# A change to a kernel

A Trainium2 kernel in raw Bass. Each change is traced through the code before it is run; then its result is given, and at the end why.

## The inputs

From the reference program:

~~~python
D_MODEL = 1024
BATCH = 1
SEQ = 128
DEPTH = 1
DEC_BATCH = 1
DEC_SEQ = 512
PAST_LEN = 128
GRID_W = 64
D_RNN = 1024
RNN_HEADS = 16
RNN_HB = D_RNN // RNN_HEADS
CONV_W = 4
RG_C = 8.0
D_POOL = 512
POOL_WINDOWS = (2, 4, 8, 16)
POOL_GROUPS = 4
POOL_GW = D_POOL // POOL_GROUPS
D_IN = 2 * D_RNN + D_POOL + 2 * D_MODEL
PEER_HEADS = 8
PEER_DKEY = 256
PEER_DHALF = PEER_DKEY // 2
N_KEYS = 128
N_EXPERTS = N_KEYS * N_KEYS
PEER_TOPK = 16
PEER_BLOCK = 128
EPS = 1e-6
POS_BASE = 10000.0
kernel_name = 'hybrid_rglru_pool_peer_flow_step'
_drawn_inputs = setup_inputs
def setup_inputs(seed: int = 0) -> dict:
    key = jax.random.key(seed)
    ks = jax.random.split(key, 32)
    f32 = jnp.float32
    def nrm(k, shape, scale):
        return jax.random.normal(k, shape, f32) * scale
    a8 = jax.random.uniform(ks[14], (DEPTH, 2, D_RNN), f32, 0.9, 0.999)
    sig = a8 ** (1.0 / RG_C)
    rg_lambda = jnp.log(sig) - jnp.log1p(-sig)
    return {
        'x_prompt': nrm(ks[0], (BATCH, SEQ, D_MODEL), 1.0),
        'x_sample': nrm(ks[1], (DEC_BATCH, DEC_SEQ, D_MODEL), 1.0),
        'state_rglru': nrm(ks[2], (DEC_BATCH, DEPTH, 2, D_RNN), 0.5),
        'c': nrm(ks[3], (DEC_BATCH, D_MODEL), 1.0),
        'c_ctx': nrm(ks[4], (D_MODEL,), 1.0),
        'norm1_g': 1.0 + nrm(ks[5], (DEPTH, D_MODEL), 0.02),
        'norm2_g': 1.0 + nrm(ks[6], (DEPTH, D_MODEL), 0.02),
        'w_mod': nrm(ks[7], (DEPTH, D_MODEL, 6 * D_MODEL), D_MODEL ** -0.5),
        'b_mod': nrm(ks[8], (DEPTH, 6 * D_MODEL), 0.01),
        'w_in': nrm(ks[9], (DEPTH, D_MODEL, D_IN), D_MODEL ** -0.5),
        'conv_w': nrm(ks[10], (DEPTH, CONV_W, D_RNN), CONV_W ** -0.5),
        'conv_b': nrm(ks[11], (DEPTH, D_RNN), 0.01),
        'rg_wa': nrm(ks[12], (DEPTH, 2, RNN_HEADS, RNN_HB, RNN_HB), RNN_HB ** -0.5),
        'rg_ba': nrm(ks[13], (DEPTH, 2, D_RNN), 0.01),
        'rg_wx': nrm(ks[15], (DEPTH, 2, RNN_HEADS, RNN_HB, RNN_HB), RNN_HB ** -0.5),
        'rg_bx': nrm(ks[16], (DEPTH, 2, D_RNN), 0.01),
        'rg_lambda': rg_lambda,
        'w_up_rnn': nrm(ks[17], (DEPTH, D_RNN, D_MODEL), D_RNN ** -0.5),
        'pool_w': nrm(ks[18], (DEPTH, POOL_GROUPS, POOL_GW, POOL_GW), POOL_GW ** -0.5),
        'pool_b': nrm(ks[19], (DEPTH, D_POOL), 0.01),
        'pool_scale': 1.0 + nrm(ks[20], (DEPTH, D_POOL), 0.02),
        'w_up_pool': nrm(ks[21], (DEPTH, D_POOL, D_MODEL), D_POOL ** -0.5),
        'w_o': nrm(ks[22], (DEPTH, D_MODEL, D_MODEL), D_MODEL ** -0.5),
        'peer_wq': nrm(ks[23], (DEPTH, D_MODEL, PEER_HEADS * PEER_DKEY), D_MODEL ** -0.5),
        'peer_keys': nrm(ks[24], (DEPTH, PEER_HEADS, 2, N_KEYS, PEER_DHALF), PEER_DHALF ** -0.5),
        'peer_u': nrm(ks[25], (DEPTH, N_EXPERTS, D_MODEL), D_MODEL ** -0.5),
        'peer_v': nrm(ks[26], (DEPTH, N_EXPERTS, D_MODEL), 1.0),
        'final_g': 1.0 + nrm(ks[27], (D_MODEL,), 0.02),
    }
def setup_inputs(seed=0):
    import zlib
    import numpy as np
    out = dict(_drawn_inputs(seed))
    spreads = {}
    factors = {'rg_ba': 32.162,
     'rg_bx': 16.334,
     'pool_b': 4.361,
     'pool_scale': 3.482,
     'final_g': 29.426,
     'conv_b': 2.73}
    for name, (base, spread) in spreads.items():
        noise = np.random.default_rng([zlib.crc32(name.encode()), seed]).standard_normal(out[name].shape)
        drawn = base * np.exp(spread * noise) if base else spread * noise
        out[name] = __import__('jax').numpy.asarray(drawn.astype(out[name].dtype))
    for name, factor in factors.items():
        out[name] = (out[name] * factor).astype(out[name].dtype)
    return out
~~~

## The kernel

This version passes the check below. Parts that the changes do not touch are left out, as marked.

~~~python
import concourse.bass as bass
from concourse import mybir
D = 1024
KC = D // 128
TA, TB = 128, 512
T = TA + TB
HALF = T // 2
NT = T // 128
HEADS, TOPK, NKEY = 8, 16, 128
SLOTS = HEADS * TOPK
EPS = 1e-6
RAW, SPL, SBANKS = 4, 2, 2
GAP = 3
W = TA + GAP + TB + 1
WH = W // 2
PADX = 16
PW = PADX + TA + PADX + TB + PADX
BIG = -3.0e38
UR, VR = 8, 4
KS = 32
TD = TB - KS
# ... lines 22 to 28 stand in the diff
    0, 8, 16, 64, 96, 104, 120, 136, 152, 156, 160, 168, 184)
NB = 112
NE = 128
B_U, B_V = NB, NB + NE
def products():
    out = [("xp", 0), ("yr", 0), ("xp", 1), ("yr", 1), ("xp", 2), ("gb", 0), ("xp", 3), ("gb", 1), ("xr", 0), ("xr", 1)]
    for m in range(KC):
        out += beside(m)
    out += [("ga", m) for m in range(2, 6)]
    for m in range(KC):
        out.append(("upr", m))
        if m + 6 < KC:
            out.append(("ga", m + 6))
    return out + [("wo", m) for m in range(KC)] + [("wq", m) for m in range(16)]
def beside(m):
    if m == 0:
        return [("xr", 2), ("ga", 0), ("ga", 1), ("upp", 0)]
    if m < 6:
        return [("xr", m + 2), ("yr", m + 1), ("gb", m + 1), ("upp", m)]
    return [("yr", 7), ("gb", 7)] if m == 6 else [("upp", 6), ("upp", 7)]
def after(name, m):
    if name == "ga":
        return [14 + m] if m >= 2 else []
    if name == "upr":
        return [22 + m]
    if name == "wo":
        return [30 + 2 * m, 31 + 2 * m] if m < 2 else [32 + m]
    return []
def stream():
    out = [("mod", m) for m in range(RAW)]
    for name, m in products():
        out.append((name, m))
        out += [("mod", n) for n in after(name, m)]
        if (name, m) == ("wq", 1):
            out += [("mod", 40 + n) for n in range(8)]
    return out
G = {p: n for n, p in enumerate(products())}
POS = {p: n for n, p in enumerate(stream())}
def dram_block(name, m):
    if name == "mod":
# ... lines 69 to 82 left out
class Chain:
# ... lines 84 to 96 left out
    def wait(self):
        if isinstance(self.base, int):
# ... lines 99 to 104 left out
def build(nc, xT, posT, cT, vecs_d, iota_d, invc_d, gw_d, pw_d, keys_d, wblk, ublk, u_tab, v_tab, ident_d, iota128_d, gel_d, gate_d, yT, st_out):
# ... lines 106 to 121 left out
    rowsX = sb("rowsX", [128, UR - VR, D])
# ... lines 123 to 132 left out
    vecs = sb("vecs", [128, V_END])
# ... lines 134 to 194 left out
    i16 = sb("i16", [128, 3, 2, SLOTS], u32)
# ... lines 196 to 198 left out
    i1b = sb("i1b", [128, 2, SLOTS // 2], bf16)
    ab = sb("ab", [128, 2, SLOTS // 2], u32)
    abf = sb("abf", [128, 2, SLOTS // 2])
    CI = sb("CI", [128, 3, SLOTS], u32)
    oh = sb("oh", [128, 2, SLOTS // 2 * TOPK], bf16)
# ... lines 204 to 206 left out
    keysel = sb("keysel", [128, 2, NT * SLOTS])
    SC = sb("SC", [128, NT * SLOTS])
    SC2 = sb("SC2", [128, NG - SLOTS])
    htok = sb("htok", [128, D])
    htok2 = sb("htok2", [128, D])
    gel = sb("gel", [128, 2, TD])
    den = sb("den", [128, NT * HEADS])
    E = sb("E", [128, NG], u32)
    Eg = sb("Eg", [128, 2, 12], u32)
    actv = sb("actv", [128, NG])
    wgt = sb("wgt", [128, NG])
    rows = sb("rows", [128, VR, D])
# ... lines 219 to 223 left out
    acc, acc2 = htok, htok2
# ... lines 225 to 229 left out
    def row(n):
        return rows[:, n, :] if n < VR else rowsX[:, n - VR, :]
    names = ("x_ld x_pk x_up c_ld pos_ld small_ld keys_ld x_sv x_re tb_ready x_ready ones_ready csig_ready c_ready sq_done sq_used ms_ready std_ready norm_t "
             "hF_ready hi_ready lo_ready prod_done xpp_ready pooled_ready poolmm_done py_ready sp_e sp_ready "
             "conv_done gates_done sig_done gates_act dir_done a_ready merged_ready score_done S_ready "
             "head_done scm_ready exp_ready tr_done htok_ready e_ready row_free act_ready gel_ready acc_ready "
# ... lines 236 to 247 left out
    row_ld = [sem(f"row_ld{j}") for j in range(UR)]
    block = nc.Block().__enter__()
    crow = gygb[0:2, :, :].rearrange("p k t -> p (k t)")[:, 0:16 * 128]
    def col(j):
        return vecs[:, j:j + 1]
    def vcol(j, n=1):
        return vecs[:, ds(j, n)]
# ... lines 255 to 273 left out
    def _(sp_):
        sp_.dma_start(cvec[:, :], cT).then_inc(s["c_ld"], 16)
        sp_.dma_start(vecs[:, :], vecs_d).then_inc(s["c_ld"], 16)
# ... lines 277 to 305 left out
        with sp_.Fori(0, NE // RAW) as i:
# ... lines 307 to 310 left out
        def value_block(i, j):
            sp_.wait_ge(raw_used[j], i + B_V // RAW - 1)
            sp_.dma_start(raw[:, j, :], v_tab[ds(i * (RAW * 128) + j * 128, 128), :]).then_inc(raw_ld[j], 16)
# ... lines 314 to 316 left out
        def gate_rows(i, half, n):
            sp_.dma_start(gates4[half][:, :, :, :].rearrange("p c n t -> p c (n t)"),
                          gate_out[0:6, :, ds(i * 8 + n, 4), :].rearrange("c p n t -> p c (n t)")).then_inc(gt_ld[half], 16)
        sp_.wait_ge(s["row_free"], NG + UR)
# ... lines 321 to 337 left out
        def eight_blocks(i):
            for half in range(2):
                sp_.wait_ge(s["wf_ready"], i * 8 + (half * 4 - 4))
                gate_rows(i, half, 4 * half)
                for j in range(RAW):
                    value_block(i * 2 + half, j)
                    sp_.wait_ge(s["wf_ready"], i * 8 + (half * 4 + j - 3))
                    gate_block(i * 2 + half, j)
        with sp_.Fori(1, NE // 16) as i:
            eight_blocks(i)
        sp_.wait_ge(s["x_pk"], 16)
        sp_.dma_start(x2[:, :, :], x_park).then_inc(s["x_up"], 16)
        with sp_.Fori(NE // 16, NE // 8) as i:
            eight_blocks(i)
        sp_.wait_ge(s["st_ready"], 1)
        sp_.dma_start(st_out, stfin[:, :, :]).then_inc(s["st_st"], 16)
        sp_.wait_ge(s["y_ready"], KC)
        sp_.dma_start(yT, hs[:, :, :]).then_inc(s["y_st"], 16)
        sp_.wait_ge(s["st_st"], 16)
        sp_.wait_ge(s["y_st"], 16)
    @block.gpsimd
    def _(pool):
        def high_of(name, m):
            g, n = G[name, m], POS[name, m]
            pool.wait_ge(raw_ld[n % RAW], n // RAW * 16 + 16)
            pool.tensor_copy(wHi[:, g % 2, :], raw[:, n % RAW, :]).then_inc(s["hi_first"], 1)
        def low_of(name, m):
            g, r, kk = G[name, m], POS[name, m] % RAW, 512 if name == "upp" else D
            if g < 2:
                pool.wait_ge(s["hi_first"], g + 1)
            else:
                pool.wait_ge(s["w_hi"], g + 1)
            pool.tensor_tensor(wLo[:, g % 2, 0:kk], raw[:, r, 0:kk], wHi[:, g % 2, 0:kk].bitcast(f32),
                               ALU.subtract).then_inc(raw_used[r], 1)
        def low(i, per, n):
            pool.wait_ge(s["w_hi"], i * per + (P_U + n + 1))
            pool.tensor_tensor(wLo[:, n % 2, :], raw[:, n % 4, :], wHi[:, n % 2, :].bitcast(f32),
                               ALU.subtract).then_inc(raw_used[n % 4], 1)
        for name, m in products():
            if G[name, m] < 2:
                high_of(name, m)
            low_of(name, m)
        def indices(i, per, col, buf, at, n, count, last=True):
            pool.tensor_copy(Eg[:, buf, at:at + n], E[:, ds(col, n)]).then_inc(s["eg_ready"], 1)
            if last:
                hold(pool, s["eg_ready"], i * per + count, s["pool_held"])
        def gather(i, per, free, n, buf, at, tab):
            hold(pool, s["row_free"], i * per + free, s["pool_held"])
# ... lines 386 to 421 stand in the diff
            return t2[:, k, h * HALF:(h + 1) * HALF]
        def product(name, m, hi, lo, kk=KC, settled=None):
            g = G[name, m]
            used(pe, name, m)
            if g >= 2:
                pe.wait_ge(psum_free[g % 2], g // 2)
            for k in range(kk):
                st = (k == 0)
                if settled is not None:
                    pe.wait_ge(s["lo_ready"], settled + k + 1)
                for a, (w_, xs) in enumerate(((wHi, (hi, lo)), (wLo, (hi,)))):
                    for b, x_ in enumerate(xs):
                        for h in range(2):
                            last = nc.tensor.matmul(P[g % 2][:, h, 0:HALF], w_[:, g % 2, k * 128:(k + 1) * 128],
                                                    cols(x_, k, h), start=(st and a == 0 and b == 0),
                                                    stop=(k == kk - 1 and a == 1))
            last.then_inc(s["prod_done"], 1)
        def norm_sum(n):
            pe.wait_ge(s["sq_used"], (n + 1) * KC)
            for h in range(2):
                last = nc.tensor.matmul(P[2][:, h, 0:HALF], ones[:, :], rstd[:, h * HALF:(h + 1) * HALF],
                                        start=True, stop=True)
            last.then_inc(s["sum_done"], 1)
        def modulation(m):
            n = POS["mod", m]
            pe.wait_ge(raw_ld[n % RAW], n // RAW * 16 + 16)
            for k in range(KC):
                last = nc.tensor.matmul(P[3][:, MODB(m), MODC + m * 2:MODC + m * 2 + 2], raw[:, n % RAW, k * 128:(k + 1) * 128],
                                        cvec[:, 2 * k:2 * k + 2], start=(k == 0), stop=(k == KC - 1))
            last.then_inc(raw_used[n % RAW], 1)
        def pool_matmul(m):
            pe.wait_ge(s["pooled_ready"], m + 1)
            if m > 0:
                pe.wait_ge(s["py_ready"], m)
            for h in range(2):
                last = nc.tensor.matmul(P[2][:, h, 0:HALF], poolw[:, m, :], pooled[:, h * HALF:(h + 1) * HALF],
                                        start=True, stop=True)
            last.then_inc(s["poolmm_done"], 1)
        def modulation_rows(r):
            if r < 2:
# ... lines 462 to 479 left out
        for half in range(2):
            pe.wait_ge(s["crow_ready"], half + 1)
            for m in range(8 * half, 8 * half + 8):
# ... lines 483 to 559 left out
                c0, c1 = ((0, TA), (TA, C0))[n]
                last = nc.tensor.transpose(P[2 + n][0:c1 - c0, k // 4, (k % 4) * 128:(k % 4 + 1) * 128],
                                           hs[:, k, c0:c1], ident[:, :])
            last.then_inc(s["tr_done"], 1)
        product("wq", 0, hHi, hLo, settled=S_H2)
        token_rows(0)
        for i in range(4):
            for j in range(4):
                if i * 4 + j < 15:
                    product("wq", i * 4 + j + 1, hHi, hLo)
                if i * 4 + j == 0:
                    token_rows(1)
                scores(i, j)
        pe.wait_ge(psum_free[0], N_PAIR)
        def expert_scores(i, n0, j):
            pe.wait_ge(raw_used[j], i + (B_U + n0) // 4)
            pe.wait_ge(s["gel_free"], i * 4 + (n0 + j + 1))
            for k in range(KC):
                for a, (w_, xs) in enumerate(((wHi, (hHi, hLo)), (wLo, (hHi,)))):
                    for b, x_ in enumerate(xs):
                        last = nc.tensor.matmul(P[0][:, j % 2, 0:TD], w_[:, j % 2, k * 128:(k + 1) * 128],
                                                x_[:, k, C0:T], start=(k == 0 and a == 0 and b == 0),
                                                stop=(k == KC - 1 and a == 1))
            last.then_inc(s["prod_done"], 1)
        with pe.Fori(0, U1 // 4 - 1) as i:
            for j in range(4):
                expert_scores(i, 0, j)
        pe.wait_ge(s["sm_ready"], 1)
        for t in range(4):
            for dst, src in ((P[1][:, 0, :], keysel[:, 0, :]), (P[1][:, 1, :], keysel[:, 1, :]), (P[3][:, 0, :], SC)):
                last = nc.tensor.transpose(dst[:, t * 128:(t + 1) * 128], src[:, (t + 1) * 128:(t + 2) * 128],
                                           ident[:, :])
        last.then_inc(s["tr2_done"], 1)
        for j in range(4):
            expert_scores(U1 // 4 - 1, 0, j)
        def gates_of(i, j):
            for q in range(2):
                pe.wait_ge(s["oh_ready"], i * 8 + (j * 2 + q + 1))
                pe.wait_ge(s["bank_free"], i * 8 + (j * 2 + q + 1))
                for n in range(4):
# ... lines 600 to 609 stand in the diff
            for k in ((4, 5, 6, 7, 2, 3, 0, 1) if first else range(KC)):
                if first and k == 2:
                    pe.wait_ge(s["bank_free"], 2 + 2 * U2)
                if first and k == 0:
                    pe.wait_ge(s["gel_free"], 2 + NE)
                for a, (w_, xs) in enumerate(((wHi, (wfHi, wfLo)), (wLo, (wfHi,)))):
                    for b, x_ in enumerate(xs):
                        last = nc.tensor.matmul(P[k // 2][:, k % 2, 0:TD], w_[:, j % 2, k * 128:(k + 1) * 128],
                                                x_[j % 2][:, :], start=(first and a == 0 and b == 0),
                                                stop=(final and a == 1))
            last.then_inc(s["prod_done"], 1)
        for j in range(4):
            values(0, j, first=(j == 0))
        with pe.Fori(1, NE // 4 - 1) as i:
            for j in range(4):
                values(i, j)
        for j in range(4):
            values(NE // 4 - 1, j, final=(j == 3))
        pe.wait_ge(s["acc_ready"], 1)
        pe.wait_ge(s["x3_ready"], 1)
        for k in range(KC):
            last = nc.tensor.transpose(P[0][:, k // 4, (k % 4) * 128:(k % 4 + 1) * 128],
                                       acc[:, k * 128:(k + 1) * 128], ident[:, :])
        pe.wait_ge(s["same_ready"], 1)
        for k in range(KC):
            last = nc.tensor.matmul(P[1][:, 0, k * KS:(k + 1) * KS], acc2[:, k * 128:(k + 1) * 128], same[:, :],
                                    start=True, stop=True)
        last.then_inc(s["accT_done"], 1)
        norm_sum(2)
    @block.scalar
    def _(act):
        def actf(out, in_, f, **kw):
            return nc.scalar.activation(out, in_, f, **kw)
        def squares(n):
            for k in range(KC):
                c = n * KC + k
                if n == 1:
                    split(G["wo", k] + 2)
                    evicted(act, "wo", k)
                if c >= 2:
# ... lines 650 to 662 left out
        def his(n0, n, dst, src, ready, r0):
            with act.Fori(0, n) as k:
                act.wait_ge(ready, k + (r0 + 1))
                actf(dst[:, ds(k, 1), :], src[:, ds(k, 1), :], ACT.Copy).then_inc(s["hi_ready"], 1)
        def normed(n, scl, sh0):
            act.wait_ge(s["ms_ready"], n + 1)
            actf(rstd[:, :], rstd[:, :], ACT.Sqrt).then_inc(s["std_ready"], 1)
            if scl is None:
                return
            act.wait_ge(s["mod_ready"], n + 1)
            with act.Fori(0, KC) as k:
# ... lines 674 to 825 left out
        def token_rows(n):
            act.wait_ge(s["tr_done"], n + 1)
            if n == 0:
                last = actf(htok[:, :].rearrange("p (h n) -> p h n", h=2), P[2][:, :, :], ACT.Copy)
            else:
                for g in range(128 // KS):
                    last = actf(htok2[g * KS:(g + 1) * KS, :].rearrange("p (h n) -> p h n", h=2), P[3][0:KS, :, :], ACT.Copy)
            last.then_inc(s["htok_ready"], 1)
        q_out(0)
        token_rows(0)
        for j in range(16):
            if j < 15:
                q_out(j + 1)
            if j == 0:
                token_rows(1)
            s_out(j)
        def gelu_out(i, n0, j):
            h = j % 2
            jj = (j + 2) % 4
            w_hi(i * 4 + (P_U + n0 + j + 2), jj, i + ((B_U + n0 + j + 2) // 4), h)
            act.wait_ge(s["prod_done"], i * 4 + (P_U + n0 + j + 1))
            if not (isinstance(i, int) and i * 4 + n0 + j < 2):
                act.wait_ge(gel_st[h], i * 32 + (n0 + j) // 2 * 16)
            actf(gel[:, h, :], P[0][:, h, 0:TD], ACT.Gelu_apprx_tanh).then_inc(s["gel_free"], 1)
            act.wait_ge(s["gel_free"], i * 4 + (n0 + j + 3))
            act.dma_start(gel_d[ds(i * 4 + (n0 + j), 1), :, 0:TD].rearrange("a p n -> (a p) n"), gel[:, h, :]
                          ).then_inc(gel_st[h], 16)
        for j in range(4):
            gelu_out(0, 0, j)
        with act.Fori(1, U1 // 4 - 2) as i:
            for j in range(4):
                gelu_out(i, 0, j)
        act.wait_ge(s["scm_ready"], 1)
        actf(SC[:, :], SCm, ACT.Exp).then_inc(s["exp_ready"], 1)
        for j in range(8):
            gelu_out(U1 // 4 - 2 + j // 4, 0, j % 4)
        def value_halves(i, j):
            if not (isinstance(i, int) and j < 2):
                w_hi(i * 4 + (P_V + j), j, i + B_V // 4, j % 2)
            act.wait_ge(s["wf_ready"], i * 4 + (j + 1))
# ... lines 866 to 878 stand in the diff
                act.sem_inc(s["act_held"], 1)
            with act.Fori(0, 2) as i:
                for j in range(4):
                    gate_block(i + (t * 4 + half * 2), j, half, i * 32 + j * 8)
            act.wait_ge(s["bank_free"], t * 32 + (half * 16 + 18))
            act.dma_start(gate_in[ds(t * 2 + half, 1), :, :].rearrange("a p m -> (a p) m"),
                          stage[:, half, :, :].rearrange("p n t -> p (n t)")).then_inc(gate_st[half], 16)
        gates_out(0, 0)
        gates_out(0, 1)
        with act.Fori(1, 3) as t:
            gates_out(t, 0)
            gates_out(t, 1)
        for half in range(2):
            act.wait_ge(gate_st[half], 3 * 16)
            for b in range(KEPT // 8):
                n = 3 * 16 + half * (KEPT // 8) + b
                gate_block(n // 4, n % 4, half, b * 8)
        act.wait_ge(s["act_ready"], 1)
        actf(wgt[:, :], actv[:, :], ACT.Gelu_apprx_tanh).then_inc(s["gel_ready"], 1)
        for j in range(1, 4):
            value_halves(0, j)
        with act.Fori(1, NE // 4) as i:
            for j in range(4):
                value_halves(i, j)
        act.wait_ge(s["x3_ready"], 2)
        squares(2)
        normed(2, None, 0)
    @block.vector
    def _(dve):
        V = nc.vector
        ch = Chain(dve, s["dve_c"], s["dve_held"])
        def los(n0, n, dst, hi, src):
            with dve.Fori(0, n) as k:
                dve.wait_ge(s["hi_ready"], k + (n0 + 1))
                V.tensor_tensor(dst[:, ds(k, 1), :], src[:, ds(k, 1), :], hi[:, ds(k, 1), :].bitcast(f32),
                                ALU.subtract).then_inc(s["lo_ready"], 1)
        def mods(m0, cnt):
            if m0:
                used(dve, "mod", m0 + cnt - 1)
            else:
                dve.wait_ge(s["crow_tr"], 1)
            for g in range(2):
                ch.link(V.tensor_tensor(mod[:, m0:m0 + cnt, g], P[3][:, MODB(m0), MODC + 2 * m0 + g:MODC + 2 * (m0 + cnt):2],
                                        vecs[:, V_BMOD + m0:V_BMOD + m0 + cnt], ALU.add))
            ch.wait()
        def scale(dst, m_sc, vg, ready):
            for g in range(2):
                last = V.scalar_tensor_tensor(out=dst[:, :, g], in0=mod[:, m_sc:m_sc + KC, g], scalar=1.0,
                                              in1=vecs[:, vg:vg + KC], op0=ALU.add, op1=ALU.mult)
# ... lines 928 to 942 left out
        def normed(n):
            with dve.Fori(0, KC) as k:
# ... lines 945 to 955 left out
        lam = vecs[:, V_LAM:V_LAM + 16]
# ... lines 957 to 975 left out
        V.tensor_tensor(pbias[:, :], vecs[:, V_PB:V_PB + 4], vecs[:, V_PS:V_PS + 4], ALU.mult)
# ... lines 977 to 980 left out
        for half in range(2):
            dve.wait_ge(s["crow_mm"], 4 * half + 4)
            V.tensor_copy(crow[:, half * 1024:(half + 1) * 1024].rearrange("p (b n) -> p b n", b=2), P[half][0:2, :, :]
# ... lines 984 to 1035 left out
        def direction(m, d):
# ... lines 1037 to 1046 left out
            for g, (c0, c1) in enumerate(((0, TA), (TA + GAP, TA + GAP + TB))):
                init = 0.0 if g == 0 else vecs[:, V_ST + d * 8 + m:V_ST + d * 8 + m + 1]
# ... lines 1049 to 1125 left out
        def place(h, t, k0):
            c = t * SLOTS + h * TOPK + k0
            return SC[:, c:c + 8]
        def search(n, now, before):
            if now is not None:
# ... lines 1131 to 1134 left out
            if before is not None:
                hb, tb_ = before
                cx = CI[:, tb_ % 3, hb * TOPK:(hb + 1) * TOPK]
                last = V.max(place(hb, tb_, 0), cand[:, :])
            ch.step(last)
            if now is not None:
# ... lines 1141 to 1144 left out
            if before is not None:
                V.max_index(cx[:, 0:8], place(hb, tb_, 0), cand[:, :])
                last = V.match_replace(cand2[:, :], place(hb, tb_, 0), cand[:, :], BIG)
            ch.step(last)
            if now is not None:
                for p in range(2):
                    last = V.max(v[:, p, 8:16], sw[:, p, :])
            if before is not None:
                last = V.max(place(hb, tb_, 8), cand2[:, :])
            ch.step(last)
            if now is not None:
                for p in range(2):
                    last = V.max_index(ix[:, p, 8:16], v[:, p, 8:16], sw[:, p, :])
            if before is not None:
                last = V.max_index(cx[:, 8:16], place(hb, tb_, 8), cand2[:, :])
            if now is not None:
# ... lines 1161 to 1166 left out
        def dots(i, per, n, vec):
            dve.wait_ge(row_ld[n % UR], i * (per // UR * 16) + (n // UR * 16 + 16))
            V.scalar_tensor_tensor(out=row(n % UR), in0=row(n % UR), scalar=1.0, in1=vec[:, :],
                                   op0=ALU.mult, op1=ALU.mult, accum_out=actv[:, ds(i * per + n, 1)]
                                   ).then_inc(s["row_free"], 1)
        dotted = [0, 0]
        def early_dots(n):
            for _ in range(min(n, dotted[1] - dotted[0])):
                dots(0, 0, dotted[0], htok)
                dotted[0] += 1
        def select(t, h0, h1):
            n = (h1 - h0) * TOPK
            c, abn, abfn, ohn = CI[:, t % 3, h0 * TOPK:h1 * TOPK], ab[:, :, 0:n], abf[:, :, 0:n], oh[:, :, 0:n * TOPK]
            ch.link(V.tensor_copy(i1b[:, :, 0:n], i16[:, t % 3, :, h0 * TOPK:h1 * TOPK]))
            ch.link(V.tensor_copy(abfn[:, 0, :], c))
            ch.step(V.tensor_scalar(abn[:, 0, :], c, 3, None, ALU.bitwise_and))
            ch.step(V.tensor_copy(abfn[:, 1, :], abn[:, 0, :]))
            ch.step(V.tensor_tensor(abfn[:, 1, :], abfn[:, 0, :], abfn[:, 1, :], ALU.subtract))
            early_dots(1)
            ch.step(V.tensor_scalar(abfn[:, 1, :], abfn[:, 1, :], 3.0, -192.0, ALU.mult, ALU.add))
            ch.step(V.scalar_tensor_tensor(out=abfn[:, 1, :], in0=abfn[:, 0, :], scalar=64.0, in1=abfn[:, 1, :],
                                           op0=ALU.is_ge, op1=ALU.mult))
            ch.step(V.tensor_tensor(abn[:, 1, :], abfn[:, 0, :], abfn[:, 1, :], ALU.add))
            early_dots(1)
            V.tensor_scalar(abn[:, 0, :], abn[:, 1, :], 4, None, ALU.logical_shift_right)
            ch.step(V.tensor_scalar(abn[:, 1, :], abn[:, 1, :], 15, None, ALU.bitwise_and))
            ch.step(V.tensor_copy(abfn, abn))
            o3 = ohn.rearrange("p a (k b) -> p a k b", b=TOPK)
            ch.step(V.tensor_tensor(o3, abfn.unsqueeze(3).broadcast_to([128, 2, n, TOPK]),
                                    iota16[:, :].unsqueeze(1).unsqueeze(1).broadcast_to([128, 2, n, TOPK]), ALU.is_equal))
            early_dots(1)
            for p in range(2):
                o4 = ohn[:, p, :].rearrange("p (h k b) -> p h k b", k=TOPK, b=TOPK)
                i4 = i1b[:, p, 0:n].rearrange("p (h b) -> p h b", b=TOPK).unsqueeze(2).broadcast_to(
                    [128, h1 - h0, TOPK, TOPK])
                ins = V.tensor_tensor(o4, o4, i4, ALU.mult)
            ch.step(ins)
            early_dots(1)
            for p in range(2):
                ins = V.tensor_reduce(keysel4[:, p, t, h0 * TOPK:h1 * TOPK], ohn[:, p, :].rearrange("p (c b) -> p c b", b=TOPK),
                                      AX.X, ALU.add)
            ins.then_inc(s["head_done"], 1)
            early_dots(1)
        def row_numbers(t, selects):
            dve.wait_ge(s["head_done"], selects)
            if t == 0:
                last = V.scalar_tensor_tensor(out=E[:, 0:SLOTS], in0=keysel[:, 0, 0:SLOTS], scalar=float(NKEY),
                                              in1=keysel[:, 1, 0:SLOTS], op0=ALU.mult, op1=ALU.add)
            else:
                for g in range(128 // KS):
                    c = SLOTS + g * KS
                    last = V.scalar_tensor_tensor(out=E[g * KS:(g + 1) * KS, SLOTS:NG], in0=keysel[0:KS, 0, c:c + KS],
                                                  scalar=float(NKEY), in1=keysel[0:KS, 1, c:c + KS], op0=ALU.mult, op1=ALU.add)
            last.then_inc(s["e_ready"], 1)
        units = [(h, t) for h in range(6) for t in range(3)] + [(6, 0), (6, 1), (7, 0), (6, 2), (7, 1), (7, 2)]
        units += [(h, t) for t in range(3, NT) for h in range(HEADS)]
        before, heads, selects = None, 0, 0
        for n, unit in enumerate(units + [None]):
            if unit is not None and unit[0] >= heads:
                heads = unit[0] + 1
                dve.wait_ge(s["S_ready"], 2 * heads)
            search(n, unit, before)
# ... lines 1229 to 1243 stand in the diff
        dve.wait_ge(s["head_done"], selects)
        sc3 = SC[:, :].rearrange("p (g k) -> p g k", k=TOPK)
        scm3 = SCm.rearrange("p (g k) -> p g k", k=TOPK)
        V.tensor_tensor(scm3, sc3, sc3[:, :, 0:1].broadcast_to([128, NT * HEADS, TOPK]), ALU.subtract
                        ).then_inc(s["scm_ready"], 1)
        dve.wait_ge(s["exp_ready"], 1)
        ch.step(V.tensor_reduce(den[:, :], sc3, AX.X, ALU.add))
# ... lines 1251 to 1257 stand in the diff
        ch.step(last)
        dve.wait_ge(s["tr2_done"], 1)
        V.tensor_copy(keysel[:, :, TA:T], P[1][:, :, :])
        ch.step(V.tensor_copy(SC[:, TA:T], P[3][:, 0, :]))
        def low(i, per, prod, n):
# ... lines 1263 to 1269 stand in the diff
                    c = i * 96 + (C0 + b * 8 + q * 4)
                    V.tensor_tensor(ohB[:, q, :, :], iota128[:, :].unsqueeze(1).broadcast_to([128, 4, 128]),
                                    keysel[:, 1:2, ds(c, 4)].rearrange("p a n -> p (a n)").unsqueeze(2).broadcast_to(
                                        [128, 4, 128]), ALU.is_equal)
                    for n in range(4):
                        last = V.tensor_scalar(ohA[:, q, n, :], iota128[:, :],
# ... lines 1276 to 1284 stand in the diff
        early_dots(4)
        low(0, 0, P_U + U1, 0)
# ... lines 1287 to 1296 stand in the diff
        def start_sums():
            V.memset(accB[:, :], 0.0)
            V.memset(acc2[:, :], 0.0)
            ch.link(V.memset(acc[:, :], 0.0))
        def row_weights():
            dve.wait_ge(s["gel_ready"], 1)
            V.tensor_tensor(wgt[:, SLOTS:NG], wgt[:, SLOTS:NG], SC2[:, :], ALU.mult)
            ch.step(V.tensor_tensor(wgt[:, 0:SLOTS], wgt[:, 0:SLOTS], SC[:, 0:SLOTS], ALU.mult))
        def weigh(i, n, into, weight):
            dve.wait_ge(row_ld[n % VR], i * (20 // VR * 16) + (NG // UR * 16 + n // VR * 16 + 16))
            dve.wait_ge(s["row_free"], i * 20 + (NG + UR + n - 1))
            V.scalar_tensor_tensor(out=into[:, :], in0=rows[:, n % VR, :], scalar=weight, in1=into[:, :],
                                   op0=ALU.mult, op1=ALU.add).then_inc(s["row_free"], 1)
        def weighs(i, c):
            weigh(i, c + c // 4, acc if c % 2 == 0 else accB, wgt[:, ds(i * 16 + c, 1)])
            if c % 4 == 3:
                weigh(i, c + c // 4 + 1, acc2, wgt[:, ds(i * 4 + (SLOTS + c // 4), 1)])
        def expert_weights(i):
            for j in range(16):
                half = j // 4 % 2
                if j % 4 == 0:
                    dve.wait_ge(gt_ld[half], i * 32 + (j // 8 * 16 + 16))
                dve.wait_ge(gs_ld[j % 4], i * 64 + (j // 4 * 16 + 16))
                if isinstance(i, int) and j == 1:
                    dve.wait_ge(s["prod_done"], P_V)
                V.tensor_tensor(wf[j % 2][:, 0:384].rearrange("p (c t) -> p c t", c=6), gates4[half][:, :, j % 4, :],
                                gsr[:, j % 4, 0:384].rearrange("p (c t) -> p c t", c=6), ALU.mult)
                V.tensor_tensor(wf[j % 2][:, 384:TD].rearrange("p (c t) -> p c t", c=2),
                                stage[:, :, ds(i * 16 + j, 1), 0:KEPT].rearrange("p c a t -> p c (a t)"),
                                gsr[:, j % 4, 384:TD].rearrange("p (c t) -> p c t", c=2), ALU.mult
                                ).then_inc(s["wf_ready"], 1)
                if not (isinstance(i, int) and j < 3):
                    weighs(i, j - 3)
                low(i, 16, P_V, j)
                dve.wait_ge(s["whi_ready"], i * 16 + (j + 1))
                V.tensor_tensor(wfLo[j % 2][:, :], wf[j % 2][:, :], wfHi[j % 2][:, :].bitcast(f32), ALU.subtract
                                ).then_inc(s["wlo_ready"], 1)
                if isinstance(i, int) and j == 0:
                    start_sums()
                if isinstance(i, int) and j == 2:
                    row_weights()
        expert_weights(0)
        with dve.Fori(1, NE // 16) as i:
# ... lines 1340 to 1342 left out
        dve.wait_ge(s["row_free"], 2 * NG + UR)
# ... lines 1344 to 1360 left out
        with dve.Fori(0, KC) as k:
            V.scalar_tensor_tensor(out=hs[:, ds(k, 1), :].rearrange("p a n -> p (a n)"),
                                   in0=x2[:, ds(k, 1), :].rearrange("p a n -> p (a n)"),
                                   scalar=vecs[:, ds(k + V_FG, 1)], in1=rstd[:, :],
                                   op0=ALU.mult, op1=ALU.mult).then_inc(s["y_ready"], 1)
    block.__exit__(None, None, None)
def layout(inputs):
# ... lines 1368 to 1386 left out
    vecs = np.concatenate([feat(a["norm1_g"][0], 8), feat(a["norm2_g"][0], 8), feat(a["b_mod"][0], 48),
# ... lines 1388 to 1415 left out
    out = dict(xT=xT, posT=posT, cT=cT, vecs=vecs, iota=iota, invc=invc, gw=gw, pw=pw, keysT=keysT, wblk=w_all, ublk=ub,
               u_tab=a["peer_u"][0], v_tab=a["peer_v"][0], ident=np.eye(128, dtype=np.float32),
# ... lines 1418 to 1436 left out
~~~

## The check

Each version is built for the chip and then run in the instruction-level simulator with its race detector on. The run must end, and the outputs must be finite and agree with the reference within bounds. A version can fail by a data race, a semaphore race, a deadlock, NaN or inf, wrong values, a read of memory that it has not written, or a refusal by the build. The simulator fills memory that was never written with NaN and refuses most reads of bytes that still belong to an earlier tile.

## Change 1, to the kernel above

~~~diff
--- before.py
+++ after.py
@@ -22,7 +22,7 @@
 C0 = TA + KS
 U1, U2 = 68, 60
 NG = SLOTS + KS * SLOTS // 128
-D1 = 96
+D1 = 88
 KEPT = 48
 PAIRS = 112
 V_N1, V_N2, V_BMOD, V_CW, V_CB, V_BA, V_BX, V_LAM, V_PB, V_PS, V_FG, V_ST, V_END = (
@@ -386,36 +386,32 @@
             pool.indirect_dma_start(out=row(n), out_offset=None, in_=tab,
                                     in_offset=bass.IndirectOffsetOnAxis(ap=Eg[:, buf, at:at + 1], axis=0)
                                     ).then_inc(row_ld[n], 16)
-        with pool.Fori(0, 1) as i:
-            for j in range(4):
-                low(i, 4, j)
+        for b in range(8):
+            low(0, 0, b)
         pool.wait_ge(s["x_pk"], 16)
         pool.wait_ge(s["e_ready"], 1)
         pool.wait_ge(s["row_free"], UR)
-        with pool.Fori(0, D1 // 24) as i:
-            for b in range(16):
-                low(i, 16, 4 + b)
-                for g in range(b * 3 // 2, (b + 1) * 3 // 2):
-                    if g % 12 == 0:
-                        indices(i, 2, i * 24 + g, g // 12, 0, 12, g // 12 + 1)
-                    gather(i, 24, g + 1, g % UR, g // 12, g % 12, u_tab)
-        for part in range(2):
-            pool.wait_ge(s["e_ready"], part + 1)
-            with pool.Fori(0, 2) as i:
-                for g in range(16):
-                    seq = D1 + 32 * part + g
-                    if g % 8 == 0:
-                        indices(i, 2, i * 16 + seq, g // 8, 0, 8, D1 // 12 + part * 4 + g // 8 + 1)
-                    gather(i, 16, seq + 1, g % UR, g // 8, g % 8, u_tab)
+        for b in range(U1 - 8):
+            low(0, 0, 8 + b)
+            for g in range(b * D1 // (U1 - 8), (b + 1) * D1 // (U1 - 8)):
+                if g % 8 == 0:
+                    indices(0, 0, g, g // 8 % 2, 0, 8, g // 8 + 1)
+                gather(0, 0, g + 1, g % UR, g // 8 % 2, g % 8, u_tab)
+        pool.wait_ge(s["e_ready"], 2)
+        with pool.Fori(0, (NG - D1) // 24) as i:
+            for g in range(24):
+                if g % 12 == 0:
+                    indices(i, 2, i * 24 + (D1 + g), (D1 // 8 + g // 12) % 2, 0, 12, D1 // 8 + g // 12 + 1)
+                gather(i, 24, D1 + g + 1, (D1 + g) % UR, (D1 // 8 + g // 12) % 2, g % 12, u_tab)
         with pool.Fori(0, NE // 16) as i:
             for half in range(2):
-                indices(i, 4, i * 16 + half * 8, half, 0, 8, 0, last=False)
-                indices(i, 4, i * 4 + (SLOTS + half * 2), half, 8, 2, D1 // 12 + 8 + half * 2 + 2)
+                indices(i, 4, i * 16 + half * 8, 1 - half, 0, 8, 0, last=False)
+                indices(i, 4, i * 4 + (SLOTS + half * 2), 1 - half, 8, 2, D1 // 8 + (NG - D1) // 12 + half * 2 + 2)
                 for g in range(8):
                     v = half * 10 + g + g // 4
-                    gather(i, 20, NG + UR - VR + v + 1, v % VR, half, g, v_tab)
+                    gather(i, 20, NG + UR - VR + v + 1, v % VR, 1 - half, g, v_tab)
                     if g % 4 == 3:
-                        gather(i, 20, NG + UR - VR + v + 2, (v + 1) % VR, half, 8 + g // 4, v_tab)
+                        gather(i, 20, NG + UR - VR + v + 2, (v + 1) % VR, 1 - half, 8 + g // 4, v_tab)
     @block.tensor
     def _(pe):
         def cols(t2, k, h):
@@ -600,10 +596,15 @@
                     last = nc.tensor.matmul(P[1][:, q, n * 128:(n + 1) * 128], ohB[:, q, n, :], ohA[:, q, n, :],
                                             start=True, stop=True)
                 last.then_inc(s["gmm_done"], 1)
-        with pe.Fori(0, U2 // 4) as i:
+        with pe.Fori(0, U2 // 4 - 1) as i:
             for j in range(4):
+                expert_scores(i, U1, j)
                 gates_of(i, j)
-                expert_scores(i, U1, j)
+        for j in range(3):
+            expert_scores(U2 // 4 - 1, U1, j)
+            gates_of(U2 // 4 - 1, j)
+        gates_of(U2 // 4 - 1, 3)
+        expert_scores(U2 // 4 - 1, U1, 3)
         def values(i, j, first=False, final=False):
             pe.wait_ge(raw_used[j], i + B_V // 4)
             pe.wait_ge(s["wlo_ready"], i * 4 + (j + 1))
@@ -866,13 +867,16 @@
             act.wait_ge(s["prod_done"], i * 4 + (P_V + j - 1))
             actf(wfHi[j % 2][:, :], wf[j % 2][:, :], ACT.Copy).then_inc(s["whi_ready"], 1)
         def gate_block(ib, j, half, off):
+            last = isinstance(ib, int) and ib * 4 + j == U2 - 1
+            if not last:
+                gelu_out(ib, U1, j)
             for q in range(2):
                 act.wait_ge(s["gmm_done"], ib * 8 + (j * 2 + q + 1))
                 dst = stage[:, half, :, ds(off + q * 4, 4)].rearrange("p n t -> p t n")
                 actf(dst, P[1][:, q, :].rearrange("p (t n) -> p t n", t=4), ACT.Copy).then_inc(s["bank_free"], 1)
-            if isinstance(ib, int) and ib * 4 + j == U2 - 1:
+            if last:
                 value_halves(0, 0)
-            gelu_out(ib, U1, j)
+                gelu_out(ib, U1, j)
         def gates_out(t, half):
             if not isinstance(t, int):
                 act.wait_ge(gate_st[half], t * 16)
@@ -1229,15 +1233,16 @@
             early_dots(2)
             if before is not None:
                 hb, tb_ = before
-                starts = {3: 0, 6: 4, 7: 7} if tb_ == 0 else {3: 0, 7: 4}
-                if hb in starts:
-                    select(tb_, starts[hb], hb + 1)
+                parts = {3: [(0, 4)], 6: [(4, 7)], 7: [(7, 8)]} if tb_ == 0 else {7: [(0, 4), (4, 8)]} if tb_ < 3 else {
+                    3: [(0, 4)], 7: [(4, 8)]}
+                for h0, h1 in parts.get(hb, ()):
+                    select(tb_, h0, h1)
                     selects += 1
                 if hb == HEADS - 1 and tb_ < 2:
                     row_numbers(tb_, selects)
                     if tb_ == 0:
                         dve.sem_inc(s["row_free"], UR)
-                        dotted[1] = 90
+                        dotted[1] = D1 - 18
                 elif n < len(units):
                     early_dots(1)
             before = unit
@@ -1251,7 +1256,8 @@
         ch.step(V.reciprocal(den[:, :], den[:, :]))
         V.tensor_tensor(sc3, sc3, den[:, :].unsqueeze(2).broadcast_to([128, NT * HEADS, TOPK]), ALU.mult
                         ).then_inc(s["sm_ready"], 1)
-        early_dots(90)
+        dotted[1] = D1 - 6
+        early_dots(D1 - 6)
         dve.wait_ge(s["sm_ready"], 1)
         for g in range(128 // KS):
             last = V.tensor_copy(SC2[g * KS:(g + 1) * KS, :], SC[0:KS, SLOTS + g * KS:SLOTS + (g + 1) * KS])
@@ -1263,7 +1269,7 @@
             dve.wait_ge(s["w_hi"], i * per + (prod + n + 1))
             V.tensor_tensor(wLo[:, n % 2, :], raw[:, n % 4, :], wHi[:, n % 2, :].bitcast(f32), ALU.subtract
                             ).then_inc(raw_used[n % 4], 1)
-        def one_hots(i, vec, final=False):
+        def one_hots(i, first, vecs, final=False):
             for b in range(12):
                 for q in range(2):
                     dve.wait_ge(s["bank_free"], i * 24 + (b * 2 + q + 1))
@@ -1276,9 +1282,9 @@
                                                keysel[:, 0:1, ds(c + n, 1)].rearrange("p a n -> p (a n)"),
                                                SC[:, ds(c + n, 1)], ALU.is_equal, ALU.mult)
                     last.then_inc(s["oh_ready"], 1)
-                if vec is not None:
-                    for g in range(b * 4 // 3, (b + 1) * 4 // 3):
-                        dots(i, 16, D1 + g, vec)
+                for g in range(b * 4 // 3, (b + 1) * 4 // 3):
+                    if g < len(vecs):
+                        dots(i, 16, first + g, vecs[g])
                 if not (final and b >= 10):
                     low(i, 12, P_U + U1, b + 2)
         dotted[1] = D1
@@ -1287,10 +1293,10 @@
         early_dots(2)
         low(0, 0, P_U + U1, 1)
         with dve.Fori(0, 2) as i:
-            one_hots(i, htok)
-        with dve.Fori(2, 4) as i:
-            one_hots(i, htok2)
-        one_hots(4, None, final=True)
+            one_hots(i, D1, [htok] * 16)
+        one_hots(2, D1, [htok] * 8 + [htok2] * 8)
+        one_hots(3, D1, [htok2] * 16)
+        one_hots(4, D1, [htok2] * 8, final=True)
         dve.wait_ge(s["row_free"], NG + UR)
         dve.sem_inc(s["act_ready"], 1)
         dve.wait_ge(s["bank_free"], 2 + 2 * U2)
~~~

### Trace

1. Hunks in order.
- `D1` goes from 96 to 88.
- Pool: eight `low` blocks come first, then 60 unrolled blocks carrying 88 gathers. A 3-trip loop of 24 gathers follows, and the value gathers use `Eg` buffer `1 - half` with new `eg_ready` counts.
- PE: `expert_scores` comes before `gates_of`, except for the last block.
- ACT: `gelu_out` comes before the eviction of P[1], except for the last block.
- DVE search: tokens 1 and 2 run both selects at head 7. The dot caps become 70 and 82.
- DVE `one_hots`: takes a start column and a list of vectors (`htok`, `htok2`), with trips 2, 3 and 4 written separately.

2. Totals. `NG` = 128 + 32 = 160. Pool lows are 8 + 60 = 68 = `U1`, and the old count was 4 + 64 = 68. In the unrolled part the last b = 59 ends at 60*88//60 = 88. The loop adds (160-88)/24 = 3 trips, 72 gathers, total 160.

3. Are `Eg` buffers rewritten while a gather still reads them? Gather g holds on `row_free` >= g+1. DVE starts that semaphore with 8, so g-7 dots are done, that is dots 0 to g-8, and each dot waited on its `row_ld`.
- Before `indices` at g, gather g-1 was held for dot g-9, so gathers up to g-9 have landed. The buffer was last used by g-16 to g-9, which fits exactly.
- At g = 88, buffer 11 % 2 = 1 was last read by 72 to 79, and gather 87 waited for dot 79.
- At 100, buffer 0 was last read by 80 to 87, and gather 99 waited for dot 91. At 112, buffer 1 was read by 88 to 99, and gather 111 waited for dot 103.
- Value half 0 writes buffer 1, last read by 136 to 147, and gather 159 waited for dot 151. Half 1 writes buffer 0, last read by 148 to 159, and value gather v=9 is preceded by a hold above 168, so all dots are done.
The flip to `1 - half` is what keeps this alternation.

4. `eg_ready` counts. The unrolled part gives 11. The loop waits for 12 and 13 plus 2i, up to 17. The first value half adds two copies and waits for 11 + 6 + 0 + 2 = 19; the second waits for 21; the step of 4 per trip matches.

5. Is `E` read before it is written? Columns 0 to 87 lie in 0:128, after `e_ready` 1. Columns 88 to 159 follow `e_ready` 2. Slots: 88 % 8 = 0 and 24 % 8 = 0, so `row_ld` and `row` rotate correctly. The last ring use of rows 0 to 3 is dots 152 to 155; the first value gather waits for 160+8-4+0+1 = 165, which is 157 dots.

6. Can the new spreading of gathers deadlock against `exp_ready`? ACT runs gelus 0 to 59 before `scm_ready`. Product 59 needs pool low 59, b = 51. Before it stand 51*88//60 = 74 gathers, the last needing `row_free` 74, that is 66 dots. DVE must perform at least 66 before waiting for `exp_ready`.
- Units: (7,0) is index 20, so the count opens at n = 21. n=22 gives 2+1 = 3. n=23 gives 2 plus two selects of five = 12. n=24 gives 13. n=25 to 40 give 15*3 + 2 = 47, and four selects give 20. The sum 95 exceeds the cap 70, so 70 are done.
- Dot 69 needs gather 69, in b = 47, block 55, whose `w_hi` comes from gelu 53, before the exp wait. The 66 needed are covered.

7. Later dots. Dot 81 needs gather 81 in b = 55, block 63; its high part comes from gelu 61, after exp, and PE runs through block 63 before `sm_ready`. `sm_ready` is signalled before these dots. After `tr2_done`, dots 82 to 85 need block 66, and PE and ACT are free to reach it. DVE's low of block 68 needs ACT at gelu 66; pool low 66 has 85 gathers before it, needing 77 dots, already done. Dots 86 and 87 need block 67. No cycle appears.

8. Dots in `one_hots`. Each trip has g from 0 to 15. Trips 0 and 1 cover 88 to 119. Trip 2 covers 120 to 127 with `htok` and 128 to 135 with `htok2`. Trip 3 covers 136 to 151, trip 4 covers 152 to 159. The token boundary is 128, as it should be. Wait values: i*32 + n//8*16 + 16; trip 4 gives 128 + 176 + 16 = 320 for column 152, the twentieth load of slot 0. The parameter `vecs` shadows the tensor, but no line in the body uses the tensor.

9. Does PE/ACT/DVE order cycle? For gate-phase block m, PE product m needs DVE low m and gelu m-2. ACT gelu m issues the high part of m+2 and needs product m, now issued before gates m. ACT's eviction of m follows and needs gates m, which need one-hots m and eviction m-1. DVE writes one-hots m after eviction m-1, then low m+2, which needs gelu m. At m = 0 and m = 30 each edge points backwards.
At the end PE runs product 58, gates 58, gates 59, product 59. ACT runs gelu 58, evict 58, evict 59, `value_halves(0, 0)`, gelu 59. `wf_ready` 1 depends on DVE passing `bank_free` 122 = 2 + 120, met by eviction 59. `value_halves(0, 0)` waits for `P_V - 1`, met by product 58. This closes.

10. PSUM. Products write P[0][:, j%2] behind `gel_free`; gates write P[1][:, q] behind `bank_free`. The swap moves no wait away from its access: `expert_scores` keeps `raw_used` and `gel_free`, `gates_of` keeps its two. The store count `bank_free` 18 after eight blocks still holds, since every eviction precedes it. The body of `w_hi` is left out; in the first phase it already ran with no gate waits beside it, in the order the gate phase now has.

11. Two selects back to back. Does select B overwrite `oh` while A's `tensor_reduce` reads it? B's first write to `oh` follows many `ch.step` waits on later DVE operations, and the Trainium skill (Tensor Engine page) states that VectorE is strict FIFO. `i1b`, `ab` and `abf` were last read by stepped operations. Token 1 select runs at n=23 and token 2 at n=24; `i16` and `CI` have three buffers, and `search` at n=24 writes buffer 0 for token 3, whose token 0 contents were used at n=21. `row_numbers(1)` waits for 5 selects, 3 + 2, all issued.

12. Nothing found fails. The riskiest new access is the reuse of `Eg` eight columns at a time, closed by `hold(pool, s["row_free"], i * per + free, ...)` in `gather`; the second is the dot cap before `exp_ready`, closed by 70 against 66. The forecast is a pass, with the remaining doubt in left-out helpers.

Verdict before the run: it passes the check (chance of passing: 85 in 100).

### Result

The version passed the check.

## Why change 1 passed

A near version failed with a data race:

~~~text
RaceCondition: Single-core race (core 0)
WRITE(Eg) without proper synchronization with prior op READ(Eg) that updates row_ld0 to 320, but this WRITE only waited on row_ld0 >= 304.
Prior Instruction I-1653 :  PL DMACopy out=[dt.float32@rows_set:[[4096, 128], [1, 1024]]] in=[dt.float32@in_u_tab_set:[[1024, 16384], [1, 1024]], dt.uint32@Eg_set+4:[[24, 128], [1, 1]], R[Pool_last_index_1651]] queue=qPoolDynamic mode=Copy oob_is_err=True cce_op=AluOpType.bypass single_packet=False ant_dge_precooked=False  update:S[row_ld0]+=16
Current Instruction I-1710 :  PL TensorCopy out=[dt.uint32@Eg_set:[[24, 128], [1, 8]]] in=[dt.uint32@E_set:R[Pool_tmp_1715][[160, 128], [1, 8]]]  update:S[eg_ready]++1
~~~

From that version to this one:

~~~diff
--- before.py
+++ after.py
@@ -406,11 +406,11 @@
         with pool.Fori(0, NE // 16) as i:
             for half in range(2):
-                indices(i, 4, i * 16 + half * 8, half, 0, 8, 0, last=False)
-                indices(i, 4, i * 4 + (SLOTS + half * 2), half, 8, 2, D1 // 8 + (NG - D1) // 12 + half * 2 + 2)
+                indices(i, 4, i * 16 + half * 8, 1 - half, 0, 8, 0, last=False)
+                indices(i, 4, i * 4 + (SLOTS + half * 2), 1 - half, 8, 2, D1 // 8 + (NG - D1) // 12 + half * 2 + 2)
                 for g in range(8):
                     v = half * 10 + g + g // 4
-                    gather(i, 20, NG + UR - VR + v + 1, v % VR, half, g, v_tab)
+                    gather(i, 20, NG + UR - VR + v + 1, v % VR, 1 - half, g, v_tab)
                     if g % 4 == 3:
-                        gather(i, 20, NG + UR - VR + v + 2, (v + 1) % VR, half, 8 + g // 4, v_tab)
+                        gather(i, 20, NG + UR - VR + v + 2, (v + 1) % VR, 1 - half, 8 + g // 4, v_tab)
     @block.tensor
     def _(pe):
~~~

The easiest place to break is the handover of `Eg` from the 24-gather loop to the value gathers. `D1 // 8` is 11, so trip 2 puts the indices of gathers 136 to 147 in buffer 1 and those of 148 to 159 in buffer 0.

Gather 159 holds `row_free` at 160. DVE adds 8 in advance, so this proves 152 dots, 0 to 151. Every reader of buffer 1 has then landed, but 152 to 159 need not have. The passing code writes `1 - half`, which is buffer 1 first. Before half 1 writes buffer 0, the last gather of half 0 holds 174, which is 166 row uses and so covers all 160 dots.

The near version wrote `half`, buffer 0 first. Its message fits exactly. The prior read is at `Eg_set+4` and raises `row_ld0` to 320, the twentieth load of slot 0: gather 152, column 4 of buffer 0. The proven wait is 304, from dot 144. The write is the eight-column `TensorCopy` into `Eg_set`.

The deciding rule comes from the code and the message: an index column may be rewritten only after a wait or an explicit drain that proves the gather reading it complete. The Trainium skill's DMA page likewise names the completion semaphore as the ordering a kernel has. Whether the near version reads wrong rows on a chip is not run.

The trace in hindsight. The forecast was right. Step 3 decided it: it places gathers 136 to 147 in buffer 1 and 148 to 159 in buffer 0, derives dot 151 from gather 159's hold, and says that the flip to `1 - half` keeps the alternation. The message's pair, 320 against 304, agrees with those numbers. The counts of 19 and 21 on `eg_ready`, 95 dots offered against the cap of 70, and the token boundary at 128 all recount. Steps 9 and 10 leaned on the left-out body of `w_hi`, and step 3 on that of `hold`. The pass settles for the simulator that these orders neither race nor deadlock.

To carry over. When index batches in a double buffer change size or number, work out which buffer the last batch of one phase leaves in flight, and compare its last gather with what the next phase's first rewrite has proved complete.
